# A change to a kernel

A Trainium2 kernel in Tile for eight cores. Each change is traced through the code before it is run; then its result is given, and at the end why.

## The inputs

From the reference program:

~~~python
D_MODEL = 1024
BATCH = 1
SEQ = 1024
DEPTH = 1
MIX_WIDTH = D_MODEL
C_CONV = MIX_WIDTH // 2
CONV_HEADS = 8
C_POOL = MIX_WIDTH - C_CONV
POOL_WINDOWS = (2, 4, 8, 16)
N_POOL_GROUPS = len(POOL_WINDOWS)
POOL_GROUP = C_POOL // N_POOL_GROUPS
CONV_K = 31
D_FF = ((8 * D_MODEL // 3 + 255) // 256) * 256
D_PLE = 256
EPS = 1e-6
kernel_name = "hybrid_conformer_conv_multiscale_pool_block"
_drawn_inputs = setup_float32
def setup_float32(seed: int = 0) -> dict:
    key = jax.random.key(0)
    ks = jax.random.split(key, 20)
    L, D = DEPTH, D_MODEL
    n = lambda k, shape, fan: jax.random.normal(k, shape, jnp.float32) * (fan ** -0.5)
    gain = lambda k, shape: 1.0 + 0.05 * jax.random.normal(k, shape, jnp.float32)
    return {
        "x": jax.random.normal(ks[0], (BATCH, SEQ, D), jnp.float32),
        "p": jax.random.normal(ks[1], (DEPTH, BATCH, SEQ, D_PLE), jnp.float32),
        "g_mix": gain(ks[2], (L, D)),
        "w_in": n(ks[3], (L, D, 2 * C_CONV + C_POOL), D),
        "conv_w": n(ks[4], (L, CONV_K, C_CONV), CONV_K),
        "conv_b": 0.02 * jax.random.normal(ks[5], (L, C_CONV), jnp.float32),
        "ln_g": gain(ks[6], (L, C_CONV)),
        "ln_b": 0.02 * jax.random.normal(ks[7], (L, C_CONV), jnp.float32),
        "pool_w": n(ks[8], (L, N_POOL_GROUPS, POOL_GROUP, POOL_GROUP), POOL_GROUP),
        "pool_scale": gain(ks[9], (L, C_POOL)),
        "w_out": n(ks[10], (L, MIX_WIDTH, D), MIX_WIDTH),
        "g_ffn": gain(ks[11], (L, D)),
        "w_gate_up": n(ks[12], (L, D, 2 * D_FF), D),
        "w_down": n(ks[13], (L, D_FF, D), D_FF),
        "g_ple_gate": gain(ks[14], (L, D)),
        "w_ple_gate": n(ks[15], (L, D, D), D),
        "w_ple_up": n(ks[16], (L, D_PLE, D), D_PLE),
        "g_ple_post": gain(ks[17], (L, D)),
        "g_final": gain(ks[18], (D,)),
    }
def setup_float32(seed=0):
    import zlib
    import numpy as np
    out = dict(_drawn_inputs(seed))
    spreads = {}
    factors = {'conv_b': 3.937, 'ln_b': 8.0, 'g_ple_gate': 8.0, 'g_ple_post': 3.139}
    for name, (base, spread) in spreads.items():
        noise = np.random.default_rng([zlib.crc32(name.encode()), seed]).standard_normal(out[name].shape)
        drawn = base * np.exp(spread * noise) if base else spread * noise
        out[name] = __import__('jax').numpy.asarray(drawn.astype(out[name].dtype))
    for name, factor in factors.items():
        out[name] = (out[name] * factor).astype(out[name].dtype)
    return out
def setup_inputs():
    return {k: jnp.asarray(v).astype(jnp.bfloat16) for k, v in setup_float32(0).items()}
~~~

## The kernel

This version passes the check below.

~~~python
import numpy as np
from concourse import mybir, bass
from concourse.libnrt import PhysicalAddress, get_dma_mask_from_physical, logical_to_physical_core_id
from concourse.masks import make_identity
AF = mybir.ActivationFunctionType
OP = mybir.AluOpType
BF = mybir.dt.bfloat16
F32 = mybir.dt.float32
EPS = 1e-6
FF = 1408
NP = 11
OWN_FIRST = 3
HU = 32
HV = 16
def input_shard_spec():
    return {
        "p": (None, None, ("core_a", "core_b", "hbm"), None),
        "w_down": (None, "hbm", None),
    }
def _count_fix():
    c = np.zeros((8, 128, 64), np.float32)
    t = np.arange(16)
    for r in range(8):
        for g, w in enumerate((2, 4, 8, 16)):
            c[r, :, 16 * g:16 * (g + 1)] = (w / np.minimum(128 * r + t + 1, w))[None, :]
    return c
def _halo_mask():
    m = np.ones((8, 32, 1), np.float32)
    m[0] = 0.0
    return m
def kernel(tc, ins, outs):
    nc = tc.nc
    V, S, G, T = nc.vector, nc.scalar, nc.gpsimd, nc.tensor
    out = outs[0]
    x = ins["x"]
    mtab = nc.inline_tensor(_halo_mask(), name="mtab")
    ctab = nc.inline_tensor(_count_fix(), name="ctab")
    sync_info = mybir.DependencyInfo(mybir.DependencyClass.Sync, mybir.DependencyReason.DATA)
    ET = mybir.EngineType
    with tc.sbuf_pool(name="sb", bufs=1) as sb, \
            tc.tile_pool(name="ps", bufs=8, space=bass.MemoryType.PSUM) as pp, \
            tc.manual_schedule(engines={ET.PE, ET.DVE, ET.Activation, ET.Pool, ET.SP}):
        def bank(name, shape=(128, 512), dt=F32):
            return pp.tile(list(shape), dt, name=name, tag="bank")
        def st(shape, dt, name, **kw):
            return sb.tile(list(shape), dt, name=name, **kw)
        def load(o, i, eng=None):
            return (eng or nc.sync).dma_start(out=o, in_=i)
        def rows(ap):
            return ap.rearrange("(k p) f -> p k f", p=128)
        def mm(o, l, r, start, stop):
            T.matmul(o, l, r, start=start, stop=stop, skip_group_check=True)
        def addr(core):
            phys = logical_to_physical_core_id(core, 0, trn_type="TRN2")
            return phys, PhysicalAddress.from_phys(phys)
        def send(i, target, pairs):
            for arm in tc.SwitchCoreId([ET.Pool], n=128):
                r = arm.logical % 8
                to = target(r)
                if to is None:
                    continue
                me, _ = addr(arm.logical)
                phys, pa = addr(arm.logical - r + to)
                mask = 0xffff if phys // 2 == me // 2 else get_dma_mask_from_physical(me, phys)
                for dst, src in pairs:
                    cc.remote_dma(dst(r), src, remote_sem=cc.sems[i if isinstance(i, int) else i(r)], pid=pa.pnc, routing_id=pa.rid,
                                  dma_engine_mask=mask, local_sem=cc.sems[S_L])
                    sent[arm.logical] = sent.get(arm.logical, 0) + bin(mask).count("1")
        def incs(src_rank, dst_rank):
            return 16 if src_rank // 4 == dst_rank // 4 else 8
        xg = st((128, 2, 8, 128), BF, "xg")
        R2 = st((128, 2, 128), F32, "R2")
        recv = st((128, 1024), BF, "recv")
        fin = st((128, 2, 8, 512), BF, "fin")
        fr4 = st((128, 8), F32, "fr4")
        coll = tc.collective(replica_groups=[list(range(8))],
                             shared_outs=[xg[:], R2[:], recv[:], fin[:], fr4[:]], sems=11)
        cc = coll.__enter__()
        S_X, S_R, S_D, S_F, S_L = 0, 1, 2, 2, 10
        sent = {}
        wab = [st((128, 2, 8, 256), BF, f"wab{i}", tag="w12", bufs=4) for i in range(2)]
        def load_ab(i, ba, c, eng=None):
            load(wab[i][:, ba, 4 * c:4 * c + 4, :], rows(ins["w_in"][0, 512 * c:512 * c + 512, 512 * ba + 256 * i:512 * ba + 256 * i + 256]), eng)
        load_ab(0, 1, 0, S)
        gmr = st((8, 128), BF, "gmr")
        load(gmr[:], ins["g_mix"][0].rearrange("(k p) -> k p", p=128), S)
        sa = st((124, 128), BF, "sa")
        load(sa[:], ins["conv_w"][0].rearrange("j (c p) -> (j c) p", p=128), S)
        S.preload_act_table(AF.Silu)
        wz = st((128, 512), BF, "wz")
        V.memset(wz[:], 0.0)
        ident = st((128, 128), BF, "ident")
        make_identity(nc, ident[:])
        nh = st((128, 2), F32, "nh")
        G.memset(nh[:], -0.5)
        wc2 = st((128, 2, 16, 4, 2), BF, "wc2")
        G.memset(wc2[:, :, 15, :, :], 0.0)
        W = HU + 128
        ux = st((128, 4, W), BF, "ux")
        uy = st((128, 4, W), BF, "uy")
        G.memset(ux[:, :, W - 1:W], 0.0)
        G.memset(uy[:, :, W - 1:W], 0.0)
        onesf = st((128, 128), F32, "onesf")
        V.memset(onesf[:], 1.0)
        ones1 = st((1, 128), BF, "ones1")
        V.memset(ones1[:], 1.0)
        onesc = st((128, 1), BF, "onesc")
        V.memset(onesc[:], 1.0)
        hident = st((128, 128), BF, "hident")
        V.tensor_scalar(hident[:], ident[:], 0.5, None, OP.mult)
        hid2 = st((128, 64), BF, "hid2")
        V.tensor_tensor(hid2[:], hident[:, 0:64], hident[:, 64:128], OP.add)
        ssx = st((128, 2), F32, "ssx")
        V.memset(ssx[:], 1.0)
        warm = bank("warm")
        pgm = bank("pgm", (128, 8), BF)
        psw = bank("psw", (128, 124), BF)
        for i in range(7):
            mm(warm[:], wz[:, 0:128], wz[:], True, True)
            if i == 4:
                T.transpose(pgm[:], gmr[:], ident[0:8, 0:8])
                T.transpose(psw[:], sa[:], ident[0:124, 0:124])
            if i == 2:
                pid = nc.partition_id()
        hb = pid % 2
        xr = st((128, 1024), BF, "xr")
        load(xr[:], x[0, bass.ds(pid * 128, 128), :])
        xh = st((HU, 1024), BF, "xh")
        load(xh[:], x[0, bass.ds((pid * 128 + 1024 - HU) % 1024, HU), :])
        wvv = st((128, 8, 512), BF, "wvv", tag="wv8")
        load_ab(0, 1, 1)
        load_ab(0, 0, 0)
        mask = st((HU, 1), F32, "mask")
        load(mask[:], mtab[bass.ds(pid, 1), :, :].rearrange("o p c -> (o p) c"))
        load_ab(0, 0, 1)
        for ba in (1, 0):
            for c in range(2):
                load_ab(1, ba, c)
        convb = st((1, 512), BF, "convb")
        load(convb[:], ins["conv_b"][:, :])
        for c in range(2):
            load(wvv[:, 4 * c:4 * c + 4, :], rows(ins["w_in"][0, 512 * c:512 * c + 512, 1024:1536]))
        poolw = st((128, 4, 128), BF, "poolw")
        load(poolw[:], ins["pool_w"][0].rearrange("g c d -> c g d"))
        psb = st((128, 512), BF, "psb")
        load(psb[:], ins["pool_scale"][:, :].broadcast_to([128, 512]))
        sv = st((24, 128), BF, "sv")
        load(sv[0:4, :], ins["ln_g"][0].rearrange("(k p) -> k p", p=128))
        load(sv[4:8, :], ins["ln_b"][0].rearrange("(k p) -> k p", p=128))
        load(sv[8:16, :], ins["g_ffn"][0].rearrange("(k p) -> k p", p=128))
        load(sv[16:24, :], ins["g_ple_gate"][0].rearrange("(k p) -> k p", p=128))
        cons = st((128, 4, 16), F32, "cons")
        load(cons[:], ctab[bass.ds(pid, 1), :, :].rearrange("o p (g t) -> (o p) g t", g=4))
        wout = st((128, 8, 1024), BF, "wout", tag="wo")
        for c in (1, 0):
            load(wout[:, 4 * c:4 * c + 4, :], rows(ins["w_out"][0, 512 * c:512 * c + 512, :]))
        def rsq(dst, src, scale, f=1.0, n=1):
            tmp = st((128, n), F32, f"rq_{dst.name}")
            V.tensor_scalar(tmp[:], src, scale / (f * f), EPS / (f * f), OP.mult, OP.add)
            G.tensor_tensor(dst[:], tmp[:], nh[:, 0:n], OP.pow)
        gm = st((128, 8), F32, "gm")
        V.tensor_copy(gm[:], pgm[:])
        lo, hi = slice(0, 64), slice(64, 128)
        def taps(h):
            own, oth = (lo, hi) if h == 0 else (hi, lo)
            src = psw[own, :].rearrange("p (j c) -> p j c", c=4)
            V.tensor_copy(wc2[own, h, :, :, :], src[:, 0:31:2, :, None].broadcast_to([64, 16, 4, 2]))
            S.activation(wc2[oth, h, 0:15, :, :], src[:, 1:30:2, :, None].broadcast_to([64, 15, 4, 2]), AF.Copy)
        taps(1)
        hT = st((128, 8, W), BF, "hT")
        junk = st((128, 1024), BF, "junk")
        S.activation(junk[:], xr[:], AF.Square, accum_out=ssx[:, 0:1])
        pt = [bank(f"pt{q}", (128, 4, W), BF) for q in range(2)]
        for k in range(8):
            T.transpose(pt[k // 4][:, k % 4, HU:], xr[:, 128 * k:128 * k + 128], ident[:])
        for k in range(8):
            T.transpose(pt[k // 4][:, k % 4, 0:HU], xh[:, 128 * k:128 * k + 128], ident[0:HU, 0:HU])
        junkh = st((HU, 1024), BF, "junkh")
        V.scalar_tensor_tensor(junkh[:], xh[:], 1.0, xh[:], OP.mult, OP.mult, accum_out=ssx[0:HU, 1:2])
        r1 = st((128, 2), F32, "r1")
        for k in range(4):
            V.tensor_scalar(hT[:, k, :], pt[0][:, k, :], gm[:, k:k + 1], None, OP.mult)
            if k == 0:
                rsq(r1, ssx[:], 1.0 / 1024, n=2)
        for k in range(4, 8):
            S.activation(hT[:, k, :], pt[1][:, k - 4, :], AF.Copy, scale=gm[:, k:k + 1])
        taps(0)
        diag = st((128, 4, 2, 16, 64), BF, "diag", tag="dg")
        wv = wc2[:].rearrange("p h m c o -> p c h m o")
        hi2 = hid2[:].rearrange("p (m o) -> p m o", o=2)
        def dg(e, c, h):
            e.tensor_tensor(diag[:, c, h].rearrange("p j (m o) -> p j m o", o=2),
                            hi2[:, None, :, :].broadcast_to([128, 16, 32, 2]),
                            wv[:, c, h, :, None, :].broadcast_to([128, 16, 32, 2]), OP.mult)
        dg1 = st((128, 128), F32, "dg1")
        dgh = st((HU, HU), F32, "dgh")
        V.tensor_scalar(dg1[:], ident[:], r1[:, 0:1], None, OP.mult)
        V.tensor_scalar(dgh[:], ident[0:HU, 0:HU], r1[0:HU, 1:2], mask[:, 0:1], OP.mult, OP.mult)
        for c in (1, 2, 3):
            dg(G, c, 1)
        dg(V, 0, 0)
        pb = [bank(f"pb{i}", (128, 2, W)) for i in range(2)]
        pa = [bank(f"pa{i}", (128, 2, W)) for i in range(2)]
        pR1 = bank("pR1", (128, W))
        R1 = st((128, W), F32, "R1")
        def ab_mms(i, ba):
            p = (pa, pb)[ba][i]
            for k in range(8):
                for m in range(2):
                    mm(p[:, m, :], wab[i][:, ba, k, 128 * m:128 * m + 128], hT[:, k, :], k == 0 and m == 0, k == 7)
        ab_mms(0, 1)
        mm(pR1[:, HU:], onesf[:], dg1[:], True, True)
        mm(pR1[:, 0:HU], onesf[0:HU, :], dgh[:], False, True)
        S.activation(R1[:], pR1[:], AF.Copy)
        ab_mms(0, 0)
        ab_mms(1, 1)
        ab_mms(1, 0)
        E = HV + 128
        v = st((128, 4, E), BF, "v")
        tb = st((128, 4, W), BF, "tb")
        ar = st((128, 4, W), BF, "ar")
        R1b = R1[:, None, :].broadcast_to([128, 2, W])
        def u_tb(i):
            sl = slice(2 * i, 2 * i + 2)
            V.tensor_tensor(tb[:, sl, :], pb[i][:], R1b, OP.mult)
            S.activation(tb[:, sl, :], tb[:, sl, :], AF.Tanh, scale=0.5)
        def u_out(i, mid):
            sl = slice(2 * i, 2 * i + 2)
            V.tensor_tensor(ar[:, sl, :], pa[i][:], R1b, OP.mult)
            mid()
            for own, oth, t in ((slice(0, 64), slice(64, 128), ux), (slice(64, 128), slice(0, 64), uy)):
                V.scalar_tensor_tensor(t[own, sl, :], tb[own, sl, :], 1.0, ar[own, sl, :], OP.add, OP.mult)
                S.activation(t[oth, sl, 0:W - 1], t[own, sl, 1:W], AF.Copy)
        u_tb(0)
        dg(V, 0, 1)
        u_out(0, lambda: None)
        u_tb(1)
        dg(V, 1, 0)
        u_out(1, lambda: dg(V, 2, 0))
        dg(V, 3, 0)
        pv = [bank(f"pv{i}", (128, 2, E)) for i in range(2)]
        def v_mms(k0, k1):
            for k in range(k0, k1):
                for m in range(4):
                    mm(pv[m // 2][:, m % 2, :], wvv[:, k, 128 * m:128 * m + 128], hT[:, k, HU - HV:], k == 0 and m % 2 == 0, k == 7)
        py = [bank(f"py{i}", (128, 256)) for i in range(2)]
        bst = st((128, 2, 6), F32, "bst")
        mixT = st((128, 8, 128), BF, "mixT")
        def conv(c):
            p = py[c // 2]
            if c % 2 == 0:
                mm(p[:], ones1[:], convb[:, 128 * c:128 * c + 256], True, False)
            for h, t in ((0, ux), (1, uy)):
                o = 128 * (c % 2) + 64 * h
                for m in range(16):
                    mm(p[:, o:o + 64], t[:, c, 2 * m + 2:2 * m + 130], diag[:, c, h, m, :], False, m == 15)
        pw = st((128, 4, 128), BF, "pw")
        V.tensor_tensor(pw[:], poolw[:], psb[:].rearrange("p (g d) -> p g d", g=4), OP.mult)
        conv(0)
        v_mms(0, 8)
        conv(1)
        for i in range(2):
            V.tensor_tensor(v[:, 2 * i:2 * i + 2, :], pv[i][:], R1[:, None, HU - HV:].broadcast_to([128, 2, E]), OP.mult)
        s2 = st((128, 4, E), BF, "s2")
        s4 = st((128, 3, E), BF, "s4")
        V.tensor_tensor(s2[:, :, 1:E], v[:, :, 1:E], v[:, :, 0:E - 1], OP.add)
        V.tensor_tensor(s4[:, :, 3:E], s2[:, 1:4, 3:E], s2[:, 1:4, 1:E - 2], OP.add)
        chunks = [(0, 3), (3, 6), (6, 9), (9, 11)]
        wgu = []
        def load_gu(ci):
            a, b = chunks[ci]
            w = (b - a) * 128
            wgu.append(st((128, 2, 8, w), BF, f"wgu{a}", tag="w12", bufs=4))
            return [load(wgu[ci][:, s], rows(ins["w_gate_up"][0, :, bass.ds(hb * FF + (s * 2816 + a * 128), w)])) for s in range(2)]
        load_gu(0)
        gu1 = load_gu(1)
        conv(2)
        psv = bank("psv", (128, 24), BF)
        T.transpose(psv[:], sv[:], ident[0:24, 0:24])
        cols = st((128, 24), F32, "cols")
        S.activation(cols[:], psv[:], AF.Copy)
        V.bn_stats(bst[:, 0, :], py[0][:])
        pq = bank("pq", (128, 4, 128))
        pq2 = bank("pq2", (128, 4, 128))
        for g in range(4):
            mm(pq2[:, g, :], pw[:, g, :], v[:, g, HV:], g == 0, True)
        vq = st((128, 4, 128), F32, "vq")
        S.activation(vq[:], pq2[:], AF.Copy)
        first = True
        for g, srcs in ((0, [s2[:, 0, HV:]]), (1, [s4[:, 0, HV:]]),
                        (2, [s4[:, 1, HV - 4 * i:E - 4 * i] for i in range(2)]),
                        (3, [s4[:, 2, HV - 4 * i:E - 4 * i] for i in range(4)])):
            for i, s in enumerate(srcs):
                mm(pq[:, g, :], pw[:, g, :], s, first, i == len(srcs) - 1)
                first = False
        V.tensor_tensor(pq[:, :, 0:16], pq[:, :, 0:16], cons[:], OP.mult)
        for g, w in enumerate((2, 4, 8, 16)):
            V.scalar_tensor_tensor(mixT[:, 4 + g, :], pq[:, g, :], 1.0 / w, vq[:, g, :], OP.mult, OP.subtract)
        conv(3)
        V.bn_stats(bst[:, 1, :], py[1][:])
        mv = st((128, 2), F32, "mv")
        V.bn_aggr(mv[:], bst[:])
        rl = st((128, 1), F32, "rl")
        rsq(rl, mv[:, 1:2], 1.0)
        LG, LB, GF, GP = 0, 4, 8, 16
        po = [bank(f"po{i}", (128, 2, 128)) for i in range(4)]
        for m in range(8):
            mm(po[m // 2][:, m % 2, :], xr[:, 128 * m:128 * m + 128], ident[:], m % 2 == 0, False)
        yn = st((128, 512), BF, "yn")
        za = st((128, 2, 128), BF, "za")
        pyt = [bank(f"pyt{i}", (128, 2, 128), BF) for i in range(2)]
        def q_part(k):
            for m in range(8):
                mm(po[m // 2][:, m % 2, :], wout[:, k, 128 * m:128 * m + 128], mixT[:, k, :], False, False)
        def yn_t(i):
            V.tensor_scalar(yn[:, 256 * i:256 * i + 256], py[i][:], mv[:, 0:1], rl[:, 0:1], OP.subtract, OP.mult)
            for c in range(2):
                T.transpose(pyt[i][:, c, :], yn[:, 256 * i + 128 * c:256 * i + 128 * c + 128], ident[:])
        for k in range(4, 7):
            q_part(k)
        yn_t(0)
        q_part(7)
        yn_t(1)
        for c in range(2):
            S.activation(mixT[:, c, :], pyt[0][:, c, :], AF.Silu, scale=cols[:, LG + c:LG + c + 1], bias=cols[:, LB + c:LB + c + 1])
        V.tensor_scalar(za[:, 1, :], pyt[1][:, 1, :], cols[:, LG + 3:LG + 4], cols[:, LB + 3:LB + 4], OP.mult, OP.add)
        V.tensor_scalar(za[:, 0, :], pyt[1][:, 0, :], cols[:, LG + 2:LG + 3], cols[:, LB + 2:LB + 3], OP.mult, OP.add)
        S.activation(mixT[:, 3, :], za[:, 1, :], AF.Silu)
        S.activation(mixT[:, 2, :], za[:, 0, :], AF.Silu)
        for k in range(2):
            q_part(k)
        for i in range(4):
            for k in range(2, 4):
                for m in range(2 * i, 2 * i + 2):
                    mm(po[i][:, m % 2, :], wout[:, k, 128 * m:128 * m + 128], mixT[:, k, :], False, k == 3)
        x1 = st((128, 8, 128), BF, "x1")
        sq = st((128, 8, 128), BF, "sq")
        for i in range(4):
            for m in range(2 * i, 2 * i + 2):
                g = cols[:, GF + m:GF + m + 1]
                if i % 2 == 0:
                    V.tensor_scalar(xg[:, 0, m, :], po[i][:, m % 2, :], g, None, OP.mult)
                else:
                    xgcp = S.activation(xg[:, 0, m, :], po[i][:, m % 2, :], AF.Copy, scale=g)
        pair = lambda r: r ^ 1
        send(S_X, pair, [(lambda r: xg[:, 1], xg[:, 0])])
        for i in (1, 3, 0, 2):
            S.activation(sq[:, 2 * i:2 * i + 2, :], po[i][:], AF.Square)
        for i in (0, 2, 1, 3):
            V.tensor_copy(x1[:, 2 * i:2 * i + 2, :], po[i][:])
        def gu_mm(i, s, half, ps):
            ci = next(c for c, (a, b) in enumerate(chunks) if a <= i < b)
            a = chunks[ci][0]
            for k in range(8):
                lhs = wgu[ci][:, s, k, 128 * (i - a):128 * (i - a) + 128]
                if half is None:
                    mm(ps[:, s, :, :], lhs, xg[:, :, k, :], k == 0 and s == 0, k == 7)
                else:
                    mm(ps[:, s, half, :], lhs, xg[:, half, k, :], k == 0 and s == 0 and half == 0, k == 7)
        act = st((128, NP, 2, 128), BF, "act")
        gub = {}
        for i in range(OWN_FIRST):
            gub[i] = bank(f"gu{i}", (128, 2, 2, 128))
        for s in range(2):
            for i in range(OWN_FIRST):
                gu_mm(i, s, 0, gub[i])
                if (s, i) == (0, 2):
                    pss = bank("pss", (128, 1))
                    for k in range(8):
                        mm(pss[:], sq[:, k, :], onesc[:], k == 0, k == 7)
                    r2 = st((128, 1), F32, "r2")
                    rsq(r2, pss[:], 1.0 / 1024)
                    dg2 = st((128, 128), F32, "dg2")
                    V.tensor_scalar(dg2[:], ident[:], r2[:, 0:1], None, OP.mult)
        def gate_load(ld, ins):
            tc.add_manual_dep(ld.ins, ins.ins.name, sync_info, reason="leave the queues free for the pair exchange")
        gate_load(gu1[1], xgcp)
        def late_loads():
            gate_load(load_gu(2)[0], r2cp)
            load_gu(3)
            wdn = st((128, NP, 1024), BF, "wdn", tag="dg")
            prow = st((128, 256), BF, "prow")
            wpu = st((128, 2, 1024), BF, "wpu", tag="wv8")
            wpg = st((128, 8, 1024), BF, "wpg", tag="wo")
            def load_dn(a, b):
                load(wdn[:, a:b, :], rows(ins["w_down"][0, 128 * a:128 * b, :]))
            def load_pg(c):
                load(wpg[:, 4 * c:4 * c + 4, :], rows(ins["w_ple_gate"][0, 512 * c:512 * c + 512, :]))
            load_dn(0, 4)
            load_pg(0)
            load_dn(4, 8)
            load_dn(8, 11)
            load(prow[:], ins["p"][0, 0])
            load(wpu[:], rows(ins["w_ple_up"][0]))
            load_pg(1)
            gpost = st((128, 1024), BF, "gpost")
            load(gpost[:], ins["g_ple_post"][:, :].broadcast_to([128, 1024]))
            gfin = st((128, 1024), BF, "gfin")
            load(gfin[:], ins["g_final"].rearrange("(o f) -> o f", o=1).broadcast_to([128, 1024]))
            return wdn, prow, wpu, wpg, gpost, gfin
        cc.wait_inc(cc.sems[S_X], 16, acquire=[xg[:, 1]])
        R2b = R2[:].rearrange("p h t -> p (h t)")[:, None, :].broadcast_to([128, 2, 256])
        for i in range(NP):
            if i in gub:
                ps = gub[i]
                for s in range(2):
                    gu_mm(i, s, 1, ps)
                    if (i, s) == (0, 0):
                        pR = bank("pR", (128, 128))
                        mm(pR[:], onesf[:], dg2[:], True, True)
                        r2cp = V.tensor_copy(R2[:, 0, :], pR[:])
                        send(S_R, pair, [(lambda r: R2[:, 1], R2[:, 0])])
                        cc.wait_inc(cc.sems[S_R], 16, acquire=[R2[:, 1]])
                        wdn, prow, wpu, wpg, gpost, gfin = late_loads()
            else:
                ps = bank(f"gu{i}", (128, 2, 2, 128))
                for s in range(2):
                    gu_mm(i, s, None, ps)
            t = st((128, 2, 256), BF, "gut", tag="gut", bufs=3)
            V.tensor_tensor(t[:], ps[:].rearrange("p s h t -> p s (h t)"), R2b, OP.mult)
            sg = st((128, 256), BF, "sg", tag="sg", bufs=3)
            S.activation(sg[:], t[:, 0, :], AF.Silu)
            V.tensor_tensor(act[:, i].rearrange("p h t -> p (h t)"), sg[:], t[:, 1, :], OP.mult)
            if i >= 9:
                for k in range(2 * (i - 9), 2 * (i - 9) + 2):
                    V.tensor_scalar(wpg[:, k, :], wpg[:, k, :], cols[:, GP + k:GP + k + 1], None, OP.mult)
        snd = st((128, 1024), BF, "snd")
        pd = [bank(f"pd{i}") for i in range(2)]
        for k in range(NP):
            for i in range(2):
                mm(pd[i][:], act[:, k, 1, :], wdn[:, k, 512 * i:512 * i + 512], k == 0, k == NP - 1)
        V.tensor_copy(snd[:, 0:512], pd[0][:])
        S.activation(snd[:, 512:1024], pd[1][:], AF.Copy)
        send(S_D, pair, [(lambda r: recv[:], snd[:])])
        ppT = bank("ppT", (128, 2, 128), BF)
        for k in range(2):
            T.transpose(ppT[:, k, :], prow[:, 128 * k:128 * k + 128], ident[:])
        pT = st((128, 2, 128), BF, "pT")
        V.tensor_copy(pT[:], ppT[:])
        for k in (4, 5):
            V.tensor_scalar(wpg[:, k, :], wpg[:, k, :], cols[:, GP + k:GP + k + 1], None, OP.mult)
        p2s = [(0, 512), (512, 768), (768, 1024)]
        p2 = [bank(f"p2{i}", (128, b - a)) for i, (a, b) in enumerate(p2s)]
        for k in range(4):
            mm(p2[0][:], act[:, k, 0, :], wdn[:, k, 0:512], k == 0, False)
        pe = [bank(f"pe{i}") for i in range(2)]
        for i in range(2):
            for k in range(2):
                mm(pe[i][:], pT[:, k, :], wpu[:, k, 512 * i:512 * i + 512], k == 0, k == 1)
        sse = st((128, 2), F32, "sse")
        for i in range(2):
            S.activation(junk[:, 0:512], pe[i][:], AF.Square, accum_out=sse[:, i:i + 1])
        for k in (6, 7):
            S.activation(wpg[:, k, :], wpg[:, k, :], AF.Copy, scale=cols[:, GP + k:GP + k + 1])
        sse1 = st((128, 1), F32, "sse1")
        V.tensor_tensor(sse1[:], sse[:, 0:1], sse[:, 1:2], OP.add)
        re = st((128, 1), F32, "re")
        rsq(re, sse1[:], 1.0 / 1024, f=0.5)
        e = st((128, 1024), BF, "e")
        for i in range(2):
            V.scalar_tensor_tensor(e[:, 512 * i:512 * i + 512], pe[i][:], re[:, 0:1], gpost[:, 512 * i:512 * i + 512], OP.mult, OP.mult)
        for k in range(4, NP):
            mm(p2[0][:], act[:, k, 0, :], wdn[:, k, 0:512], False, False)
        x2r = st((128, 1024), BF, "x2r")
        x2T = st((128, 8, 128), BF, "x2T")
        ss2 = st((128, 3), F32, "ss2")
        ce = st((128, 1024), BF, "ce")
        cc.wait_inc(cc.sems[S_D], 16, acquire=[recv[:]])
        def residual(i):
            a, b = p2s[i]
            for m in range(a // 128, b // 128):
                mm(p2[i][:, 128 * m - a:128 * m - a + 128], x1[:, m, :], ident[:], False, True)
            V.tensor_tensor(x2r[:, a:b], p2[i][:], recv[:, a:b], OP.add)
            S.activation(junk[:, a:b], x2r[:, a:b], AF.Square, accum_out=ss2[:, i:i + 1])
            V.tensor_tensor(ce[:, a:b], e[:, a:b], x2r[:, a:b], OP.add)
        residual(0)
        px = [bank(f"px{i}", (128, 4, 128), BF) for i in range(2)]
        for k in range(NP):
            mm(p2[1][:], act[:, k, 0, :], wdn[:, k, 512:768], k == 0, False)
        residual(1)
        for m in range(4):
            T.transpose(px[0][:, m, :], x2r[:, 128 * m:128 * m + 128], ident[:])
        S.activation(x2T[:, 0:4, :], px[0][:], AF.Copy)
        for k in range(NP):
            mm(p2[2][:], act[:, k, 0, :], wdn[:, k, 768:1024], k == 0, False)
        residual(2)
        for m in range(2):
            T.transpose(px[1][:, m, :], x2r[:, 512 + 128 * m:512 + 128 * m + 128], ident[:])
        V.tensor_copy(x2T[:, 4:6, :], px[1][:, 0:2, :])
        pgs = [(0, 512), (512, 832), (832, 1024)]
        pg = [bank(f"pg{i}", (128, b - a)) for i, (a, b) in enumerate(pgs)]
        def gate(i, k0, k1):
            a, b = pgs[i]
            for k in range(k0, k1):
                mm(pg[i][:], x2T[:, k, :], wpg[:, k, a:b], k == 0, k == 7)
        gate(0, 0, 4)
        ss2s = st((128, 1), F32, "ss2s")
        V.tensor_reduce(ss2s[:], ss2[:], mybir.AxisListType.X, OP.add)
        r3 = st((128, 1), F32, "r3")
        rsq(r3, ss2s[:], 1.0 / 1024, f=0.5)
        for m in range(2, 4):
            T.transpose(px[1][:, m, :], x2r[:, 512 + 128 * m:512 + 128 * m + 128], ident[:])
        V.tensor_copy(x2T[:, 6:8, :], px[1][:, 2:4, :])
        gate(0, 4, 8)
        gate(1, 0, 8)
        gate(2, 0, 8)
        x3 = st((128, 1024), BF, "x3")
        x3g = st((128, 1024), BF, "x3g")
        th = st((128, 1024), BF, "th")
        ob = st((128, 1024), BF, "ob")
        ss4 = st((128, 3), F32, "ss4")
        ss4e = st((128, 1), F32, "ss4e")
        ms4 = st((128, 1), F32, "ms4")
        r4 = st((128, 1), F32, "r4")
        def blk(i):
            return slice(*pgs[i])
        def tanh(i):
            S.activation(th[:, blk(i)], pg[i][:], AF.Tanh, scale=r3[:, 0:1])
        def gate_e(i):
            V.tensor_tensor(th[:, blk(i)], th[:, blk(i)], e[:, blk(i)], OP.mult)
        def add(i):
            V.tensor_tensor(x3[:, blk(i)], th[:, blk(i)], ce[:, blk(i)], OP.add)
        def square_v(i):
            V.scalar_tensor_tensor(junk[:, blk(i)], x3[:, blk(i)], 1.0 / 1024, x3[:, blk(i)], OP.mult, OP.mult, accum_out=ss4[:, i:i + 1])
        def square_s(i):
            S.activation(th[:, blk(i)], x3[:, blk(i)], AF.Square, scale=1.0 / 32, accum_out=ss4[:, i:i + 1])
        def scale_g(e_, a, b):
            e_.tensor_tensor(x3g[:, a:b], x3[:, a:b], gfin[:, a:b], OP.mult)
        root = lambda r: 0 if r else None
        sem = lambda r: S_F + r
        tanh(0)
        gate_e(0)
        tanh(1)
        tanh(2)
        add(0)
        square_s(0)
        scale_g(V, 0, 512)
        send(sem, root, [(lambda r: fin[:, 0, r, :], x3g[:, 0:512])])
        gate_e(1)
        gate_e(2)
        add(1)
        square_s(1)
        add(2)
        V.tensor_scalar(ss4e[:], ss4[:, 0:1], EPS, None, OP.add)
        square_v(2)
        V.scalar_tensor_tensor(ms4[:], ss4[:, 1:2], ss4[:, 2:3], ss4e[:], OP.add, OP.add)
        scale_g(V, 512, 1024)
        G.tensor_tensor(r4[:], ms4[:], nh[:, 0:1], OP.pow)
        send(sem, root, [(lambda r: fin[:, 1, r, :], x3g[:, 512:1024])])
        send(sem, root, [(lambda r: fr4[:, r:r + 1], r4[:])])
        for i in range(2):
            V.tensor_scalar(ob[:, 512 * i:512 * i + 512], x3g[:, 512 * i:512 * i + 512], r4[:, 0:1], None, OP.mult)
        for arm in tc.SwitchCoreId([ET.Pool], n=128):
            cc.wait_inc(cc.sems[S_L], sent[arm.logical], block_collective=True,
                        acquire_for_writing=[xg[:, 0], R2[:, 0], snd[:], x3g[:], r4[:]])
            if arm.logical % 8 == 0:
                for r in range(1, 8):
                    cc.wait_inc(cc.sems[S_F + r], 3 * incs(r, 0), acquire=[fin[:, 0, r, :], fin[:, 1, r, :], fr4[:, r:r + 1]])
        coll.__exit__(None, None, None)
        osb = st((128, 8, 1024), BF, "osb", tag="dg")
        with tc.If(pid == 0):
            for i in range(2):
                load(out[0, 0:128, 512 * i:512 * i + 512], ob[:, 512 * i:512 * i + 512])
            for r in (1, 4, 5, 2, 3, 6, 7):
                V.tensor_scalar(osb[:, r, :].rearrange("p (c f) -> p c f", c=2), fin[:, :, r, :], fr4[:, r:r + 1], None, OP.mult)
                load(out[0, 128 * r:128 * r + 128, :], osb[:, r, :])
~~~

## The check

Each version is built for the chip and then run in the instruction-level simulator with its race detector on. The run must end, and the outputs must be finite and agree with the reference within bounds. A version can fail by a data race, a semaphore race, a deadlock, NaN or inf, wrong values, a read of memory that it has not written, or a refusal by the build. The simulator fills memory that was never written with NaN and refuses most reads of bytes that still belong to an earlier tile. Tile gives a tile its slot at its first write; tiles of one tag take their slots in the order in which the code first writes them, while other ready work may be reordered; a deadlock over slots is found when the kernel is built.

## Change 1, to the kernel above

~~~diff
--- before.py
+++ after.py
@@ -12,6 +12,7 @@
 OWN_FIRST = 3
 HU = 32
 HV = 16
+NH = 448
 def input_shard_spec():
     return {
         "p": (None, None, ("core_a", "core_b", "hbm"), None),
@@ -71,10 +72,10 @@
         xg = st((128, 2, 8, 128), BF, "xg")
         R2 = st((128, 2, 128), F32, "R2")
         recv = st((128, 1024), BF, "recv")
-        fin = st((128, 2, 8, 512), BF, "fin")
-        fr4 = st((128, 8), F32, "fr4")
+        fin = st((128, 8, NH), BF, "fin")
+        fin2 = st((128, 8, 513 - NH // 2), F32, "fin2")
         coll = tc.collective(replica_groups=[list(range(8))],
-                             shared_outs=[xg[:], R2[:], recv[:], fin[:], fr4[:]], sems=11)
+                             shared_outs=[xg[:], R2[:], recv[:], fin[:], fin2[:]], sems=11)
         cc = coll.__enter__()
         S_X, S_R, S_D, S_F, S_L = 0, 1, 2, 2, 10
         sent = {}
@@ -102,29 +103,35 @@
         G.memset(uy[:, :, W - 1:W], 0.0)
         onesf = st((128, 128), F32, "onesf")
         V.memset(onesf[:], 1.0)
-        ones1 = st((1, 128), BF, "ones1")
-        V.memset(ones1[:], 1.0)
+        onesb = st((128, 128), BF, "onesb")
+        G.memset(onesb[:], 1.0)
+        convb = st((128, 512), BF, "convb")
+        G.memset(convb[:], 0.0)
         onesc = st((128, 1), BF, "onesc")
         V.memset(onesc[:], 1.0)
         hident = st((128, 128), BF, "hident")
         V.tensor_scalar(hident[:], ident[:], 0.5, None, OP.mult)
         hid2 = st((128, 64), BF, "hid2")
         V.tensor_tensor(hid2[:], hident[:, 0:64], hident[:, 64:128], OP.add)
-        ssx = st((128, 2), F32, "ssx")
+        ssx = st((128, 3), F32, "ssx")
         V.memset(ssx[:], 1.0)
         warm = bank("warm")
         pgm = bank("pgm", (128, 8), BF)
         psw = bank("psw", (128, 124), BF)
-        for i in range(7):
+        def warm_up():
             mm(warm[:], wz[:, 0:128], wz[:], True, True)
-            if i == 4:
-                T.transpose(pgm[:], gmr[:], ident[0:8, 0:8])
-                T.transpose(psw[:], sa[:], ident[0:124, 0:124])
-            if i == 2:
-                pid = nc.partition_id()
+        for i in range(3):
+            warm_up()
+        pid = nc.partition_id()
+        for i in range(2):
+            warm_up()
+        T.transpose(pgm[:], gmr[:], ident[0:8, 0:8])
+        T.transpose(psw[:], sa[:], ident[0:124, 0:124])
+        warm_up()
         hb = pid % 2
         xr = st((128, 1024), BF, "xr")
-        load(xr[:], x[0, bass.ds(pid * 128, 128), :])
+        for i in range(2):
+            load(xr[:, 512 * i:512 * i + 512], x[0, bass.ds(pid * 128, 128), 512 * i:512 * i + 512])
         xh = st((HU, 1024), BF, "xh")
         load(xh[:], x[0, bass.ds((pid * 128 + 1024 - HU) % 1024, HU), :])
         wvv = st((128, 8, 512), BF, "wvv", tag="wv8")
@@ -136,8 +143,7 @@
         for ba in (1, 0):
             for c in range(2):
                 load_ab(1, ba, c)
-        convb = st((1, 512), BF, "convb")
-        load(convb[:], ins["conv_b"][:, :])
+        load(convb[0:1, :], ins["conv_b"][:, :])
         for c in range(2):
             load(wvv[:, 4 * c:4 * c + 4, :], rows(ins["w_in"][0, 512 * c:512 * c + 512, 1024:1536]))
         poolw = st((128, 4, 128), BF, "poolw")
@@ -169,20 +175,22 @@
         taps(1)
         hT = st((128, 8, W), BF, "hT")
         junk = st((128, 1024), BF, "junk")
-        S.activation(junk[:], xr[:], AF.Square, accum_out=ssx[:, 0:1])
+        for i in range(2):
+            S.activation(junk[:, 512 * i:512 * i + 512], xr[:, 512 * i:512 * i + 512], AF.Square, accum_out=ssx[:, 2 * i:2 * i + 1])
+        S.activation(junk[0:HU, :], xh[:], AF.Square, accum_out=ssx[0:HU, 1:2])
         pt = [bank(f"pt{q}", (128, 4, W), BF) for q in range(2)]
         for k in range(8):
             T.transpose(pt[k // 4][:, k % 4, HU:], xr[:, 128 * k:128 * k + 128], ident[:])
         for k in range(8):
             T.transpose(pt[k // 4][:, k % 4, 0:HU], xh[:, 128 * k:128 * k + 128], ident[0:HU, 0:HU])
-        junkh = st((HU, 1024), BF, "junkh")
-        V.scalar_tensor_tensor(junkh[:], xh[:], 1.0, xh[:], OP.mult, OP.mult, accum_out=ssx[0:HU, 1:2])
+        warm_up()
         r1 = st((128, 2), F32, "r1")
-        for k in range(4):
-            V.tensor_scalar(hT[:, k, :], pt[0][:, k, :], gm[:, k:k + 1], None, OP.mult)
-            if k == 0:
-                rsq(r1, ssx[:], 1.0 / 1024, n=2)
-        for k in range(4, 8):
+        for k in range(6):
+            V.tensor_scalar(hT[:, k, :], pt[k // 4][:, k % 4, :], gm[:, k:k + 1], None, OP.mult)
+            if k == 4:
+                V.tensor_tensor(ssx[:, 0:1], ssx[:, 0:1], ssx[:, 2:3], OP.add)
+        rsq(r1, ssx[:, 0:2], 1.0 / 1024, n=2)
+        for k in range(6, 8):
             S.activation(hT[:, k, :], pt[1][:, k - 4, :], AF.Copy, scale=gm[:, k:k + 1])
         taps(0)
         diag = st((128, 4, 2, 16, 64), BF, "diag", tag="dg")
@@ -194,11 +202,12 @@
                             wv[:, c, h, :, None, :].broadcast_to([128, 16, 32, 2]), OP.mult)
         dg1 = st((128, 128), F32, "dg1")
         dgh = st((HU, HU), F32, "dgh")
+        dg(V, 0, 0)
         V.tensor_scalar(dg1[:], ident[:], r1[:, 0:1], None, OP.mult)
         V.tensor_scalar(dgh[:], ident[0:HU, 0:HU], r1[0:HU, 1:2], mask[:, 0:1], OP.mult, OP.mult)
+        dg(V, 0, 1)
         for c in (1, 2, 3):
             dg(G, c, 1)
-        dg(V, 0, 0)
         pb = [bank(f"pb{i}", (128, 2, W)) for i in range(2)]
         pa = [bank(f"pa{i}", (128, 2, W)) for i in range(2)]
         pR1 = bank("pR1", (128, W))
@@ -209,10 +218,10 @@
                 for m in range(2):
                     mm(p[:, m, :], wab[i][:, ba, k, 128 * m:128 * m + 128], hT[:, k, :], k == 0 and m == 0, k == 7)
         ab_mms(0, 1)
+        ab_mms(0, 0)
         mm(pR1[:, HU:], onesf[:], dg1[:], True, True)
         mm(pR1[:, 0:HU], onesf[0:HU, :], dgh[:], False, True)
         S.activation(R1[:], pR1[:], AF.Copy)
-        ab_mms(0, 0)
         ab_mms(1, 1)
         ab_mms(1, 0)
         E = HV + 128
@@ -232,7 +241,6 @@
                 V.scalar_tensor_tensor(t[own, sl, :], tb[own, sl, :], 1.0, ar[own, sl, :], OP.add, OP.mult)
                 S.activation(t[oth, sl, 0:W - 1], t[own, sl, 1:W], AF.Copy)
         u_tb(0)
-        dg(V, 0, 1)
         u_out(0, lambda: None)
         u_tb(1)
         dg(V, 1, 0)
@@ -249,7 +257,7 @@
         def conv(c):
             p = py[c // 2]
             if c % 2 == 0:
-                mm(p[:], ones1[:], convb[:, 128 * c:128 * c + 256], True, False)
+                mm(p[:], onesb[:], convb[:, 128 * c:128 * c + 256], True, False)
             for h, t in ((0, ux), (1, uy)):
                 o = 128 * (c % 2) + 64 * h
                 for m in range(16):
@@ -487,7 +495,7 @@
         for m in range(2):
             T.transpose(px[1][:, m, :], x2r[:, 512 + 128 * m:512 + 128 * m + 128], ident[:])
         V.tensor_copy(x2T[:, 4:6, :], px[1][:, 0:2, :])
-        pgs = [(0, 512), (512, 832), (832, 1024)]
+        pgs = [(0, NH), (NH, 848), (848, 1024)]
         pg = [bank(f"pg{i}", (128, b - a)) for i, (a, b) in enumerate(pgs)]
         def gate(i, k0, k1):
             a, b = pgs[i]
@@ -505,13 +513,14 @@
         gate(1, 0, 8)
         gate(2, 0, 8)
         x3 = st((128, 1024), BF, "x3")
-        x3g = st((128, 1024), BF, "x3g")
+        x3gf = st((128, 513), F32, "x3gf")
+        x3g = x3gf[:].bitcast(BF)
         th = st((128, 1024), BF, "th")
         ob = st((128, 1024), BF, "ob")
         ss4 = st((128, 3), F32, "ss4")
         ss4e = st((128, 1), F32, "ss4e")
         ms4 = st((128, 1), F32, "ms4")
-        r4 = st((128, 1), F32, "r4")
+        r4 = x3gf[:, 512:513]
         def blk(i):
             return slice(*pgs[i])
         def tanh(i):
@@ -534,8 +543,8 @@
         tanh(2)
         add(0)
         square_s(0)
-        scale_g(V, 0, 512)
-        send(sem, root, [(lambda r: fin[:, 0, r, :], x3g[:, 0:512])])
+        scale_g(V, 0, NH)
+        send(sem, root, [(lambda r: fin[:, r, :], x3g[:, 0:NH])])
         gate_e(1)
         gate_e(2)
         add(1)
@@ -544,23 +553,23 @@
         V.tensor_scalar(ss4e[:], ss4[:, 0:1], EPS, None, OP.add)
         square_v(2)
         V.scalar_tensor_tensor(ms4[:], ss4[:, 1:2], ss4[:, 2:3], ss4e[:], OP.add, OP.add)
-        scale_g(V, 512, 1024)
-        G.tensor_tensor(r4[:], ms4[:], nh[:, 0:1], OP.pow)
-        send(sem, root, [(lambda r: fin[:, 1, r, :], x3g[:, 512:1024])])
-        send(sem, root, [(lambda r: fr4[:, r:r + 1], r4[:])])
-        for i in range(2):
-            V.tensor_scalar(ob[:, 512 * i:512 * i + 512], x3g[:, 512 * i:512 * i + 512], r4[:, 0:1], None, OP.mult)
+        scale_g(V, NH, 1024)
+        G.tensor_tensor(r4, ms4[:], nh[:, 0:1], OP.pow)
+        send(sem, root, [(lambda r: fin2[:, r, :], x3gf[:, NH // 2:513])])
+        for i in range(2):
+            V.tensor_scalar(ob[:, 512 * i:512 * i + 512], x3g[:, 512 * i:512 * i + 512], r4, None, OP.mult)
         for arm in tc.SwitchCoreId([ET.Pool], n=128):
             cc.wait_inc(cc.sems[S_L], sent[arm.logical], block_collective=True,
-                        acquire_for_writing=[xg[:, 0], R2[:, 0], snd[:], x3g[:], r4[:]])
+                        acquire_for_writing=[xg[:, 0], R2[:, 0], snd[:], x3gf[:]])
             if arm.logical % 8 == 0:
                 for r in range(1, 8):
-                    cc.wait_inc(cc.sems[S_F + r], 3 * incs(r, 0), acquire=[fin[:, 0, r, :], fin[:, 1, r, :], fr4[:, r:r + 1]])
+                    cc.wait_inc(cc.sems[S_F + r], 2 * incs(r, 0), acquire=[fin[:, r, :], fin2[:, r, :]])
         coll.__exit__(None, None, None)
         osb = st((128, 8, 1024), BF, "osb", tag="dg")
         with tc.If(pid == 0):
             for i in range(2):
                 load(out[0, 0:128, 512 * i:512 * i + 512], ob[:, 512 * i:512 * i + 512])
             for r in (1, 4, 5, 2, 3, 6, 7):
-                V.tensor_scalar(osb[:, r, :].rearrange("p (c f) -> p c f", c=2), fin[:, :, r, :], fr4[:, r:r + 1], None, OP.mult)
+                for src, o in ((fin[:, r, :], slice(0, NH)), (fin2[:, r, 0:512 - NH // 2].bitcast(BF), slice(NH, 1024))):
+                    V.tensor_scalar(osb[:, r, o], src, fin2[:, r, 512 - NH // 2:513 - NH // 2], None, OP.mult)
                 load(out[0, 128 * r:128 * r + 128, :], osb[:, r, :])
~~~

### Trace

1. The hunks, in order.
- `NH = 448` is added.
- `fin` becomes (128, 8, 448) bf16. `fin2` (128, 8, 289) fp32 replaces `fr4` in `shared_outs`.
- `onesb` (128x128) replaces `ones1`. `convb` becomes (128, 512), zeroed by GpSimd. `ssx` gets three columns. `warm_up` runs six times early.
- `xr` loads in two halves, and `convb[0:1, :]` is loaded.
- The squares are three ScalarE activations into `junk`. A seventh `warm_up` follows the `pt` transposes. VectorE evacuates `hT` k = 0..5 and ScalarE k = 6, 7.
- `dg(V, 0, 0)` and `dg(V, 0, 1)` move earlier. `ab_mms(0, 0)` moves ahead of the `pR1` matmuls.
- The conv bias matmul uses `onesb`.
- `pgs` gets new cuts. `x3g` and `r4` become views of `x3gf`. Ranks 1..7 send twice, the root waits `2 * incs`, and the final scaling is split.

2. Slots of tag "bank", 8 in all, taken at first write. Does the longer life of `warm` close a cycle?
- First writes run `warm`, `pgm`, `psw`, `pt0`, `pt1`: five slots. The last `warm_up` follows on PE and waits on no slot, so `warm` can then be released.
- PE next writes `pb0` (6th), `pa0` (7th), `pR1` (8th). `pb1` and `pa1` need two freed slots.
- `pgm` frees after `V.tensor_copy(gm[:], pgm[:])`, `psw` after `taps(0)`, `pt0` and `pt1` after the `hT` copies. None of these readers needs `pb1` or `pa1`.
- `pR1` needs `dg1` and `dgh` from VectorE, which need `r1` from GpSimd's pow. That pow is issued before the `dg(G, c, 1)` calls.
- `dg(V, 0, 0)` reads `wc2[:, 0]`, written by `taps(0)` just above it. `dg(V, 0, 1)` reads `wc2[:, 1]` from `taps(1)`. Row 15 of the `oth` halves comes from `G.memset(wc2[:, :, 15, :, :], 0.0)`. No cycle forms.

3. `warm` is never read and every write has `start=True`. The late write lands in its own live tile, which shares a bank with no other live tile.

4. Sum of squares.
- i = 0 accumulates `xr[:, 0:512]` into `ssx[:, 0:1]`. i = 1 accumulates `xr[:, 512:1024]` into `ssx[:, 2:3]`. The halo goes into `ssx[0:32, 1:2]`.
- At k = 4, `V.tensor_tensor(ssx[:, 0:1], ssx[:, 0:1], ssx[:, 2:3], OP.add)` forms the full sum. `rsq(r1, ssx[:, 0:2], ...)` follows the loop with n = 2, matching `tmp` (128, 2).
- Partitions 32..127 of column 1 hold the memset's 1.0, so they are finite, and only `r1[0:HU, 1:2]` is read.
- Does each `accum_out` start fresh? The Trainium skill does not say. Two printed lines show consecutive activations accumulating into separate columns and then being added: `accum_out=sse[:, i:i + 1]` and `sse1`. The result there depends on a fresh start per instruction, as here.
- `junk[0:HU, :]` is overwritten on the same engine, a tracked write after write on one tile.

5. Two engines on bank `pt1`. VectorE reads `pt[1][:, 0, :]` and `[:, 1, :]` (k = 4, 5: 4 // 4 = 1, 4 % 4 = 0). ScalarE reads `pt[1][:, 2, :]` and `[:, 3, :]` (k − 4 = 2, 3). Can they collide?
- The Trainium skill, "PSUM — Partial Sum Buffer", states that two engines on one bank and quadrant collide even read against read at disjoint columns.
- Both readers address the one tile `pt1` outside any critical section, and Tile serializes two engines' accesses to the same bank within a tensor.
- The order is VectorE k = 5, then ScalarE k = 6. ScalarE's earlier work (`taps(1)`, the squares) waits on no later VectorE instruction. `taps(0)` puts VectorE then ScalarE on `psw`, also a forward edge.
- All eight `hT[:, k, :]` are written, each once.

6. Conv bias.
- `G.memset(convb[:], 0.0)` precedes `load(convb[0:1, :], ...)` in the code, on one tile, so the load waits for it.
- `mm(p[:], onesb[:], convb[:, 128 * c:128 * c + 256], True, False)` contracts over 128 rows: row 0 gives the bias and 127 rows give zero. For c = 0 it reads columns 0:256, for c = 2 columns 256:512.
- Both operands are bf16 in SBUF, and GpSimd memsets only SBUF.

7. The `pR1` matmuls. The first has `start=True` and clears its own bank's bits. The second overwrites columns 0:32 where the bits are clear. `pa0` is a different bank, so moving `ab_mms(0, 0)` ahead does not touch these bits. `R1` is written before `u_tb(0)` reads it.

8. `pgs` widths are 448, 400 and 176 fp32, each at most 512, covering 0..1024. `scale_g(V, 0, 448)` follows `add(0)`, which writes `x3[:, 0:448]`. `scale_g(V, 448, 1024)` follows `add(1)` and `add(2)`. The three `ss4` columns still cover all 1024 columns.

9. Layout of `x3gf`, 513 fp32 = 2052 bytes a partition.
- `x3g` has 1026 bf16 elements. Elements 0:448 are bytes 0..896, elements 448:1024 bytes 896..2048.
- `r4` is word 512, bytes 2048..2052, written by the GpSimd pow in fp32.
- The second send reads `x3gf[:, 224:513]`, bytes 896..2052, 289 words. `fin2[:, r, :]` has 513 − 224 = 289 words.
- Every byte sent has a writer earlier in the code: `scale_g(V, NH, 1024)` and the pow. The first send reads bytes 0..896, disjoint from both later writes.
- If dependencies were kept per tile, the later writes would depend on the first send. They are evidently kept per region, and the base likewise writes `x3g[:, 512:1024]` after sending `x3g[:, 0:512]`. Tracking through `bitcast` is not printed.
- bf16 pairs viewed as fp32: the high half is a finite bf16, so its exponent is not all ones and no word reads as NaN or inf. Source and destination are both fp32, so nothing is cast.

10. Semaphores.
- The removed third send takes one increment with it. Ranks 1..7 now send twice on `S_F + r` = 3..9, and `S_D` = 2 and `S_L` = 10 stay apart.
- The root waits `2 * incs(r, 0)`: 32 for r = 1..3, 16 for r = 4..7. This is the full count of both sends, so no partial sum meets it.
- `sent` is summed inside `send`, so the `S_L` wait follows automatically. `acquire_for_writing` names all of `x3gf[:]`.

11. The root's scaling.
- `fin2[:, r, 0:288].bitcast(BF)` is 576 elements, and `slice(448, 1024)` is 576. The scalar is word 288, the sent `r4`, fp32.
- For r = 1 the `fin2` row starts at byte 1156, for r = 7 at byte 8092, both multiples of 4.
- Both reads lie inside the acquired `fin[:, r, :]` and `fin2[:, r, :]`. Rank 0's slots are never read, since rank 0 writes from `ob`.

12. Space per partition. `fin` plus `fin2` is 7168 + 9248 = 16416 bytes against 16384 + 32 before. `junkh` frees 2048 bytes. `convb` and `onesb` reserve the same bytes as their one-partition forms. The total falls.

13. Weighing. No step found a fault. The riskiest new access is ScalarE's read of `pt[1]` beside VectorE's, closed by both addressing the one tile `pt1`, whose bank Tile serializes. Next is the send of `x3gf[:, NH // 2:513]`, whose bytes are all written by the two lines directly above it and awaited by `2 * incs(r, 0)`. What remains open is the builder's handling of the `bitcast` views. The version is expected to pass.

Verdict before the run: it passes the check (chance of passing: 80 in 100).

### Result

The version passed the check.

## Why change 1 passed

A near version read memory that it had not written, or went out of bounds:

~~~text
concourse.bass_interp.WorkerFailure: Worker process crashed during simulation: 1 (exit code 1), 2 (exit code 1), 3 (exit code 1), 4 (exit code 1), 5 (exit code 1)
Worker 1 raised RuntimeError: Attempt to read data for sbuf tensor x3_1549 (id: 113) accessed memory that's partially uninitialized
(The other workers' errors are in this exception's `raised`, and on stderr.)
~~~

From that version to this one (the hunks that bear on the fault; 5 others are left out):

~~~diff
--- before.py
+++ after.py
@@ -13,4 +13,5 @@
 HU = 32
 HV = 16
+NH = 448
 def input_shard_spec():
     return {
@@ -495,5 +496,5 @@
             T.transpose(px[1][:, m, :], x2r[:, 512 + 128 * m:512 + 128 * m + 128], ident[:])
         V.tensor_copy(x2T[:, 4:6, :], px[1][:, 0:2, :])
-        pgs = [(0, 400), (400, 832), (832, 1024)]
+        pgs = [(0, NH), (NH, 848), (848, 1024)]
         pg = [bank(f"pg{i}", (128, b - a)) for i, (a, b) in enumerate(pgs)]
         def gate(i, k0, k1):
@@ -542,6 +544,6 @@
         add(0)
         square_s(0)
-        scale_g(V, 0, 512)
-        send(sem, root, [(lambda r: fin[:, r, :], x3g[:, 0:512])])
+        scale_g(V, 0, NH)
+        send(sem, root, [(lambda r: fin[:, r, :], x3g[:, 0:NH])])
         gate_e(1)
         gate_e(2)
~~~

The place most easily broken is the early scaling of `x3`. When `scale_g(V, 0, NH)` runs, the only write to `x3` so far is `add(0)`, which fills `x3[:, blk(0)]`, the columns of `pgs[0]`. The rule comes from the code: the end of that first read must not pass the end of `pgs[0]`. Here `pgs = [(0, NH), (NH, 848), (848, 1024)]` and `scale_g(V, 0, NH)` both take `NH = 448`, so the read equals the write. `scale_g(V, NH, 1024)` comes after `add(1)` and `add(2)`, which fill columns 448 to 1023.

The near version cut `pgs` at `(0, 400)` but kept `scale_g(V, 0, 512)`. Columns 400 to 511, 112 in all, belong to `(400, 832)` and are written only later, by `add(1)`. The message reports a read of `x3_1549` that is "partially uninitialized". It names the tensor, not the instruction; in the printed lines `scale_g(V, 0, 512)` is the first read of `x3` that passes the columns already written. The read before it, `square_s(0)`, stays inside `blk(0)`.

The same `scale_g(V, 0, 512)` stands in the original passing kernel, where `pgs` began with `(0, 512)` and covered it. On a chip the near version would likely send those 112 columns computed from stale bytes (not run).

The trace in hindsight. Step 8 decided it: `scale_g(V, 0, 448)` follows `add(0)`, which writes `x3[:, 0:448]`. Step 13 named the `pt[1]` reads and the second send as the risks and left this read out, yet the near version broke on it.

Step 4 (a fresh start for each `accum_out`) and step 9 ("evidently kept per region") argued from the passing code, and step 9 left tracking through `bitcast` unprinted. The pass settles for the check that the builder accepts the `bitcast` views and that the split sums give values within bounds. It settles nothing on the chip for the two engines reading `pt[1]` (not run).

To carry over. When a change moves the cut points of a column-block list such as `pgs`, check every read of the same tile that has its own bounds and sits between the block writes: its range must lie inside the blocks already written at that line.
